# A change to a kernel

A Trainium2 kernel in Tile. Each change is traced through the code before it is run; then its result is given, and at the end why.

## The inputs

From the reference program:

~~~python
D_MODEL = 1024
BATCH = 1
SEQ = 256
DEPTH = 2
HEAD_DIM = 64
GROUP_W = D_MODEL // 4
MIX_W = 4 * GROUP_W
DIFF_HEADS = GROUP_W // HEAD_DIM
DIFF_QK_DIM = HEAD_DIM // 2
CONV_W = GROUP_W
CONV_KERNEL = 31
GMLP_HEADS = GROUP_W // HEAD_DIM
GMLP_W = GROUP_W
CHUNK = 128
FOX_HEADS = GROUP_W // HEAD_DIM
FOX_W = GROUP_W
D_FF = ((8 * D_MODEL // 3 + 127) // 128) * 128
Q_BLOCK = 128
N_MOD = 9
EPS = 1e-6
NEG_INF = -1e30
DIFF_Q0 = 0
DIFF_K0 = DIFF_Q0 + DIFF_HEADS * 2 * DIFF_QK_DIM
DIFF_V0 = DIFF_K0 + DIFF_HEADS * 2 * DIFF_QK_DIM
CONV0 = DIFF_V0 + DIFF_HEADS * HEAD_DIM
GMLP0 = CONV0 + 2 * CONV_W
FOX_Q0 = GMLP0 + 2 * GMLP_W
FOX_K0 = FOX_Q0 + FOX_W
FOX_V0 = FOX_K0 + FOX_W
FOX_F0 = FOX_V0 + FOX_W
IN_COLS = FOX_F0 + FOX_HEADS
DIL_GROUPS = ((128, 1), (512, 4), (2048, 16))
HEADS_PER_DIL_GROUP = 4
N_HEADS_A = HEADS_PER_DIL_GROUP * len(DIL_GROUPS)
N_HEADS_B = 6
N_HEADS_C = 6
N_HEADS = N_HEADS_A + N_HEADS_B + N_HEADS_C
MIX_WIDTH = N_HEADS * HEAD_DIM
def setup_inputs(seed=0):
    out = dict(first_inputs(seed))
    for name, value in second_inputs(seed + 1).items():
        if name != "x":
            out[name + "_2"] = value
    return out
def setup_inputs(seed=0):
    import zlib
    import numpy as np
    out = dict(_drawn_inputs(seed))
    spreads = {}
    factors = {'diff_qk_g': 7.763,
     'diff_out_g': 5.028,
     'conv_b': 7.022,
     'conv_norm_g': 5.49,
     'conv_norm_b': 8.0,
     'gmlp_norm_g': 8.0,
     'gmlp_norm_b': 8.0,
     'gmlp_bs': 3.074,
     'fox_qk_g': 8.0}
    for name, (base, spread) in spreads.items():
        noise = np.random.default_rng([zlib.crc32(name.encode()), seed]).standard_normal(out[name].shape)
        drawn = base * np.exp(spread * noise) if base else spread * noise
        out[name] = jnp.asarray(drawn.astype(out[name].dtype))
    for name, factor in factors.items():
        out[name] = (out[name] * factor).astype(out[name].dtype)
    return out
~~~

## The kernel

This version passes the check below. Parts that the changes do not touch are left out, as marked.

~~~python
import math
from contextlib import ExitStack
import concourse.bass as bass
from concourse import mybir
from concourse._compat import with_exitstack
F = mybir.dt.float32
R = mybir.dt.float32r
AF = mybir.ActivationFunctionType
OP = mybir.AluOpType
AX = mybir.AxisListType
P = 128
D = 1024
S = 256
L = 2
DFF = 2816
DFF2 = 4096
NFB = DFF // 256
KT = D // P
NEG = -1e30
EPS = 1e-6
FFN_BLOCKS = [[(256 * b, 256), (DFF + 256 * b, 256)] for b in range(NFB)]
MIX_BLOCKS = [[(768, 512)], [(2304, 260)], [(1792, 512)], [(0, 512)], [(1280, 512)], [(512, 256)]]
MIX_OUT = [3, 2, 1, 0]
GROUPS = [2, 0, 1]
QKV_BLOCKS = [[(1536 * t + 512 * g, 512)] for g in GROUPS for t in range(3)]
GATE_BLOCKS = [[(4608 + 512 * i, 512)] for i in range(6)]
UP_BLOCKS = [[(512 * b, 512)] for b in range(8)]
ADA_ORDER = [v for i in range(3) for v in (3 * i + 1, 3 * i, 3 * i + 2)]
def width(block):
    return sum(n for _, n in block)
def in_sizes(blocks):
    return [2 * width(b) for b in blocks for _ in range(4)]
def out_sizes(k):
    return [1024] * (k // P)
def packed(sizes):
    at, where = 0, {}
    for name, n in sizes:
        where[name] = (at, n)
        at += n
    return where, at
COLS, NCOLS = packed([
    ("c", 8), ("norm_g", 48), ("ada_b", 144), ("norm_mix_2", 16), ("norm_mlp_2", 16), ("diff_qk_g", 4),
    ("diff_out_g", 2), ("conv_w", 124), ("conv_b", 4), ("conv_norm_g", 4), ("conv_norm_b", 4), ("gmlp_bs", 8),
    ("fox_qk_g", 4), ("fox_fb", 8), ("diff_lambda", 256)])
CON, NCON = packed([
    ("ident", 128), ("ones", 128), ("causal", 256), ("dil", 768), ("strict", 384), ("tail", 128), ("head", 128),
    ("cos", 32), ("sin", 32), ("pair", 128)])
TABLES = {
    AF.Exp: "natural_log_exp_and_others", AF.Ln: "natural_log_exp_and_others", AF.Silu: "silu_and_others",
    AF.Sigmoid: "sigmoid_and_others", AF.Gelu_apprx_tanh: "gelu_apprx_tanh_and_others",
}
class Plan:
    def __init__(self):
        self.clock = dict(pe=0.0, act=0.0, dve=0.0, pool=0.0, dma=0.0)
        self.written, self.read, self.mark, self.count = {}, {}, 0.0, 0
    @property
    def now(self):
        return self.clock["pe"]
    @staticmethod
    def box(ap):
        pitch = ap.ap[0][0]
        p, a = divmod(ap.offset, pitch)
        return p, p + ap.ap[0][1], a, a + 1 + sum(s * (n - 1) for s, n in ap.ap[1:])
    @staticmethod
    def meet(a, b):
        return a[0] < b[1] and b[0] < a[1] and a[2] < b[3] and b[2] < a[3]
    def stamps(self, table, ap):
        box = self.box(ap)
        return [stamp for b, stamp in table.get(ap.name, ()) if self.meet(box, b)]
    def put(self, table, ap, stamp):
        box = self.box(ap)
        kept = [e for e in table.get(ap.name, ()) if not (box[0] <= e[0][0] and e[0][1] <= box[1] and box[2] <= e[0][2] and e[0][3] <= box[3]
                                                         and (table is self.written or e[1][1] == stamp[1]))]
        table[ap.name] = kept + [(box, stamp)]
    def wrote(self, ap, t, eng):
        self.put(self.written, ap, (t, eng))
    def ready(self, ap):
        return max([t for t, _ in self.stamps(self.written, ap)], default=0.0) + 0.1
    def after(self, eng, stamp):
        t, by = stamp
        if by == eng:
            return t + (0.13 if eng == "dve" else 0.0)
        return t + (0.06 if eng == "pe" else 0.2 if by == "pe" else 0.14)
    def note(self, eng, cost, outs, ins):
        self.count += 1
        t = self.clock[eng]
        for a in ins + outs:
            for stamp in self.stamps(self.written, a):
                t = max(t, self.after(eng, stamp))
        for a in outs:
            for stamp in self.stamps(self.read, a):
                t = max(t, self.after(eng, stamp))
        t += cost
        self.clock[eng] = t
        for a in ins:
            self.put(self.read, a, (t, eng))
        for a in outs:
            self.wrote(a, t, eng)
        if eng != "pe":
            self.mark = max(self.mark, t + 0.1)
class Engine:
    def __init__(self, plan, key, eng):
        self.plan, self.key, self.eng, self.table = plan, key, eng, None
    def cost(self, op, out, ins, kw):
        n = 1
        for x in out.shape[1:]:
            n *= x
        n = n / 1000
        if self.key == "pe":
            if op == "transpose":
                return 0.11
            if ins[0].dtype == R:
                return 0.4219 * n
            return max(1.675 * n, 0.218)
        if self.key == "act":
            aps = sum(isinstance(kw.get(x), bass.AP) for x in ("scale", "bias", "accum_out"))
            return 0.05 + 0.88 * n + 0.093 * aps
        if self.key == "pool":
            return 0.47 if op == "tensor_tensor" else 0.16 if n < 0.1 else 0.1 + 3.0 * n
        if op == "reciprocal":
            return 0.07 + 6.4 * n
        if op == "scalar_tensor_tensor":
            return 0.13 + 1.04 * n
        if op == "bn_stats":
            return 0.34
        if op == "tensor_reduce":
            return 0.07 + 1.04 * ins[0].shape[1] * (ins[0].shape[2] if len(ins[0].shape) > 2 else 1) / 1000
        if op in ("tensor_scalar", "tensor_copy"):
            return 0.13 + (1.04 if str(ins[0].space) == bass.MemoryType.PSUM else 0.52) * n
        return 0.07 + 1.04 * n
    def __getattr__(self, op):
        fn = getattr(self.eng, op)
        def call(*args, **kw):
            if self.key == "act" and op == "activation":
                table = TABLES.get(args[2])
                if table not in (None, self.table):
                    self.eng.preload_act_table_set(table)
                    self.table = table
                    self.plan.note("act", 1.28, [], [])
            aps = [a for a in list(args) + list(kw.values()) if isinstance(a, bass.AP)]
            out = aps[0]
            outs = [out] + ([kw["accum_out"]] if isinstance(kw.get("accum_out"), bass.AP) else [])
            ins = [a for a in aps[1:] if a is not kw.get("accum_out")]
            self.plan.note(self.key, self.cost(op, out, ins, kw), outs, ins)
            return fn(*args, **kw)
        return call
class Ring:
    def __init__(self, pool, tag, n):
        self.pool, self.tag, self.n, self.free, self.count = pool, tag, n, n, 0
    def take(self, shape, dt=F):
        assert self.free > 0, self.tag
        self.free -= 1
        self.count += 1
        return self.pool.tile(shape, dt, name=f"{self.tag}{self.count}", tag=self.tag, bufs=self.n)
    def put(self, n=1):
        self.free += n
        assert self.free <= self.n, self.tag
    def has(self, n):
        return self.free >= n
class Background:
    def __init__(self, plan, width):
        self.plan, self.urgent, self.rest, self.width = plan, [], [], width
    def add(self, gen, urgent=False, due=0.0):
        e = [gen, due, self.urgent if urgent else self.rest]
        e[2].append(e)
        return e
    def step(self, e):
        self.plan.mark, n = 0.0, self.plan.count
        try:
            next(e[0])
            e[1] = max(e[1], self.plan.mark)
        except StopIteration:
            e[2].remove(e)
            e[2] = None
            return True
        return self.plan.count > n
    def tick(self):
        n = 0
        for e in self.urgent + self.rest[: self.width]:
            if e[2] is not None and e[1] <= self.plan.now:
                n += self.step(e)
        return n
    def idle(self):
        due = [e[1] for e in self.urgent + self.rest[: self.width] if e[1] > self.plan.now]
        self.plan.clock["pe"] = min(due + [self.plan.now + 0.2])
@with_exitstack
def two_blocks(ctx: ExitStack, tc, w, out, dbg=None, stages=99):
    nc = tc.nc
    pool = ctx.enter_context(tc.tile_pool(name="sb", bufs=1))
    psum = ctx.enter_context(tc.tile_pool(name="ps", bufs=1, space=bass.MemoryType.PSUM))
    ctx.enter_context(tc.manual_schedule())
    NRAW, NBASE, NMOST, NARENA, SPARE = 8, 18, 16, 40, 6
    SKEW = 8
    TAPS = 4
    APART = 3
    EARLY = 4
    FIRST = [1, 2, 4, 6, 8]
    WHOLE = (3, 5)
    plan = Plan()
    pe, ve, sc_, gp = (Engine(plan, k, e) for k, e in (("pe", nc.tensor), ("dve", nc.vector), ("act", nc.scalar), ("pool", nc.gpsimd)))
    arena = Ring(pool, "c4", NARENA)
    evr = Ring(pool, "ev", 4)
    smr = Ring(pool, "sm", 8)
    dlr = Ring(pool, "dl", 2)
    psr = Ring(psum, "bank", 8)
    bg = Background(plan, 4)
    serial = [0]
    def name(x):
        serial[0] += 1
        return f"{x}{serial[0]}"
    def stat(n=1):
        return pool.tile([P, 16], F, name=name("st"), tag="st", bufs=32)[:, :n]
    mine = dict(held=0, quota=3)
    def aux_free(n=1):
        return psr.free - max(0, mine["quota"] - mine["held"]) >= n
    def aux(shape=(P, 512)):
        return psr.take(list(shape))
    def room(n=1):
        return arena.free - max(0, NBASE - st["held"]) >= n
    def until(cond):
        while not cond():
            yield
    def ripe(*aps):
        return until(lambda: all(plan.ready(a) <= plan.now + 0.1 for a in aps))
    def wait(cond, what):
        n = 0
        while not cond():
            pump()
            if not bg.tick():
                bg.idle()
            flush()
            n += 1
            assert n < 20000, (what, st, arena.free, psr.free, mine, smr.free, dlr.free, evr.free, describe())
    def describe():
        o = []
        for e in bg.urgent + bg.rest:
            g, names = e[0], []
            while g is not None and hasattr(g, "gi_frame") and g.gi_frame:
                names.append((g.__name__, g.gi_frame.f_lineno))
                g = g.gi_yieldfrom
            o.append(names)
        return o
    def drain(entries):
        n = 0
        while True:
            left = [e for e in entries if e[2] is not None]
            if not left:
                return
            pump()
            moved = bg.tick()
            for e in left:
                if e[2] is bg.rest and e not in bg.rest[: bg.width] and e[1] <= plan.now:
                    moved += bg.step(e)
            if not moved:
                bg.idle()
            flush()
            n += 1
            assert n < 20000, (st, plan.clock, arena.free, psr.free, mine, smr.free, dlr.free, evr.free, describe(), [e[1] for e in bg.urgent + bg.rest])
    units = []
    def add(nm, l, sizes, whole=lambda i: False):
        at = 0
        for i, n in enumerate(sizes):
            units.append((w[nm][l, at * P:(at + n) * P].rearrange("(p n) -> p n", p=P), n, "whole" if whole(i) else None))
            at += n
    parts = []
    for l in range(L):
        for i in range(3):
            at = len(units)
            if i == 1:
                add("w_in", l, in_sizes(MIX_BLOCKS), lambda i: i // 4 in WHOLE)
                add("w_out", l, out_sizes(D), lambda i: True)
            else:
                add(f"ffn{i // 2 + 1}_w_in", l, in_sizes(FFN_BLOCKS))
                add(f"ffn{i // 2 + 1}_w_out", l, out_sizes(DFF))
            parts.append(units[at:])
    units.clear()
    for l in range(L):
        at = len(units)
        add("w_in_2", l, in_sizes(QKV_BLOCKS + GATE_BLOCKS))
        in_, units[at:] = units[at:], []
        units += in_[:4 * len(QKV_BLOCKS)]
        for i, (nm, k) in enumerate((("w_out_a_2", 256), ("w_out_b_2", 384), ("w_out_c_2", 384))):
            units += in_[4 * len(QKV_BLOCKS) + 8 * i:][:8]
            add(nm, l, out_sizes(k))
        add("w_o_2", l, out_sizes(D))
        add("w_up_2", l, in_sizes(UP_BLOCKS))
        add("w_down_2", l, out_sizes(DFF2))
    def modulation(l, *vs):
        return [(w["ada_w"][l, at * P:(at + 1024) * P].rearrange("(p n) -> p n", p=P), 1024, (l, v, k))
                for v in vs for k in range(KT) for at in [(v * KT + k) * 1024]]
    stream = []
    among = {0: (modulation(0, 2, 4, 3, 5, 7, 6), 0, 50), 2: (modulation(0, 8) + modulation(1, 1, 0, 2), 10, 60),
             3: (modulation(1, 4, 3, 5, 7, 6), 8, 60), 5: (modulation(1, 8), 12, 56)}
    for part, us in enumerate(parts):
        if part == 0:
            sc0, sh0 = modulation(0, 1), modulation(0, 0)
            for c in range(4):
                stream += [u for k in (2 * c, 2 * c + 1) for u in (sc0[k], sh0[k])] + [us[4 * b + c] for b in range(EARLY)]
            us = us[4 * EARLY:]
        extra, a, b = among.get(part, ([], 0, 1))
        k = 0
        for i, u in enumerate(us):
            while k < len(extra) and k < (i - a) * len(extra) / (b - a):
                stream.append(extra[k])
                k += 1
            stream.append(u)
        stream += extra[k:]
    stream += units
    st = dict(fetch=0, conv=0, raws=0, held=0, made=0, released=0, want=0, hurry=0)
    raw_of, chunks = {}, []
    def spare(n=1):
        return arena.free >= n and (st["held"] + n <= NBASE or arena.free >= n + SPARE)
    def fetch():
        while st["fetch"] < len(stream) and st["raws"] < NRAW and spare():
            ap, n = stream[st["fetch"]][:2]
            t = arena.take([P, 1024])
            nc.sync.dma_start(t[:, :n], ap)
            begin = max(plan.clock["dma"], plan.now)
            plan.clock["dma"] = begin + n * 1.42e-3
            plan.wrote(t, plan.clock["dma"] + 2.0, "dma")
            raw_of[st["fetch"]] = t
            st["fetch"] += 1
            st["raws"] += 1
            st["held"] += 1
    def next_raw():
        del raw_of[st["conv"]]
        st["conv"] += 1
        st["raws"] -= 1
    def pump(force=False, most=None, goal=None):
        while True:
            fetch()
            i = st["conv"]
            if i >= st["fetch"] or i == most or st["made"] == goal:
                return
            ap, n, what = stream[i]
            raw = raw_of[i]
            ahead = st["made"] - st["want"]
            if not force and (st["made"] < 4 * EARLY or plan.ready(raw) > plan.now + 0.3):
                return
            if what == "whole":
                chunks.append((raw, None))
                st["made"] += 1
                next_raw()
                continue
            if what is not None:
                if not ada_unit(raw, *what):
                    return
                arena.put()
                st["held"] -= 1
                next_raw()
                continue
            if st["made"] - st["released"] >= NMOST or not (spare(2) or (force and ahead <= 0 and arena.free >= 2)):
                return
            if not force and st["hurry"] and ahead >= 4:
                return
            late = max(plan.clock["act"], plan.clock["dve"]) - plan.now
            if not force and late > (0.5 if ahead >= 5 else 2.0 if ahead >= 3 else 4.0):
                return
            hi, lo = arena.take([P, 1024], R), arena.take([P, 1024], R)
            st["held"] += 1
            arena.put()
            sc_.copy(hi[:, :n], raw[:, :n])
            ve.tensor_tensor(lo[:, :n], raw[:, :n], hi[:, :n].bitcast(F), op=OP.subtract)
            chunks.append((hi, lo))
            st["made"] += 1
            next_raw()
    def chunk():
        i = st["want"]
        n = 0
        while len(chunks) <= i:
            pump(True, goal=min(i + 2, 4 * EARLY) if EARLY <= i < 4 * EARLY else i + 1 if i < EARLY else None)
            if len(chunks) <= i and not bg.tick():
                bg.idle()
            flush()
            n += 1
            assert n < 20000, (st, arena.free, describe())
        st["want"] += 1
        c = chunks[i]
        chunks[i] = None
        return c
    back = []
    def release(c):
        back.append(1 if c[1] is None else 2)
    def flush():
        for n in back:
            st["released"] += 1
            st["held"] -= n
            arena.put(n)
        back.clear()
    def tick():
        pump()
        bg.tick()
        flush()
    h = []
    col = pool.tile([P, NCOLS], F, name="col")
    nc.scalar.dma_start(col, w["cols"])
    for tt in range(2):
        h.append(pool.tile([P, D], F, name=f"h{tt}"))
    con = pool.tile([P, NCON], F, name="con")
    small = pool.tile([P, 2], F, name="small")
    gp.memset(small[:, 0:1], EPS)
    gp.memset(small[:, 1:2], -0.5)
    C = lambda nm, a=0, n=None: con[:, CON[nm][0] + a:CON[nm][0] + (a + n if n else CON[nm][1])]
    K = lambda nm, a=0, n=None: col[:, COLS[nm][0] + a:COLS[nm][0] + (a + n if n else COLS[nm][1])]
    ident, ones, eps = C("ident"), C("ones"), small[:, 0:1]
    ones_r = pool.tile([P, P], R, name="ones_r")
    cond = pool.tile([P, KT], F, name="cond")
    cond_row = pool.tile([P, D], F, name="cond_row")
    gains = pool.tile([P, 16], F, name="gains")
    ws = pool.tile([P, 4, P], F, name="ws")
    def layer_setup(l):
        g = gains[:, 8 * l:8 * l + 8]
        li = 0.8 - 0.6 * math.exp(-0.3 * l)
        ve.tensor_scalar(g[:, 0:1], K("diff_qk_g", 2 * l, 1), 32 ** -0.5, None, op0=OP.mult)
        ve.tensor_scalar(g[:, 1:2], K("diff_out_g", l, 1), 1.0 - li, None, op0=OP.mult)
        ve.tensor_scalar(g[:, 2:3], K("fox_qk_g", 2 * l, 1), 1.0, None, op0=OP.mult)
        ve.tensor_scalar(g[:64, 2:3], K("fox_qk_g", 2 * l, 1)[:64], 64 ** -0.5, None, op0=OP.mult)
        lv = K("diff_lambda", 128 * l, 128)
        pr, e = stat(2), stat(2)
        yield from until(lambda: evr.has(1))
        tmp = evr.take([P, 512])
        for j in range(2):
            ve.tensor_tensor(tmp[:, 32 * j:32 * j + 32], lv[:, 64 * j:64 * j + 32], lv[:, 64 * j + 32:64 * j + 64], op=OP.mult)
        ve.tensor_reduce(pr, tmp[:, :64].rearrange("p (a b) -> p a b", b=32), axis=AX.X, op=OP.add)
        evr.put()
        sc_.activation(e, pr, AF.Exp)
        ve.tensor_tensor(g[:, 3:4], e[:, 1:2], e[:, 0:1], op=OP.subtract)
        ve.tensor_scalar(g[:, 3:4], g[:, 3:4], li, None, op0=OP.subtract)
    def rpow(src, scale):
        n = src.shape[-1]
        a, b = stat(n), stat(n)
        sc_.activation(a, src, AF.Ln, scale=scale, bias=eps)
        sc_.activation(b, a, AF.Exp, scale=-0.5)
        return b
    def rpow_pool(src, scale):
        a, b = stat(1), stat(1)
        gp.tensor_scalar(a, src, scale, EPS, op0=OP.mult, op1=OP.add)
        gp.tensor_tensor(b, a, small[:, 1:2], op=OP.pow)
        return b
    ada_acc, mod_val, mod_there = {}, {}, {}
    def ada_unit(raw, l, v, kt):
        key = (l, v)
        if v % 3 != 2:
            t = mod_tile(l, v)
            ve.tensor_tensor_reduce(raw, raw, cond_row, scale=1.0, scalar=K("ada_b", 72 * l + 8 * v + kt, 1), op0=OP.mult, op1=OP.add,
                                    accum_out=t[:, kt:kt + 1])
            if kt + 1 in (FIRST if key in ((0, 0), (0, 1)) else [KT]):
                a = slice(mod_there[key], kt + 1)
                if v % 3 == 1:
                    ve.scalar_tensor_tensor(t[:, a], t[:, a], 1.0, K("norm_g", 24 * l + 8 * (v // 3) + a.start, a.stop - a.start),
                                            op0=OP.add, op1=OP.mult)
                mod_there[key] = a.stop
            return True
        if key not in ada_acc:
            if not room(3):
                return False
            ada_acc[key] = arena.take([P, D]), arena.take([P, D])
            br = ada_acc[key][1]
            nc.sync.dma_start(br[0:1], w["ada_b"][l:l + 1, v * D:(v + 1) * D])
            plan.wrote(br, plan.now + 3.0, "dma")
        acc, br = ada_acc[key]
        c = cond[:, kt:kt + 1]
        if kt == 0:
            ve.tensor_scalar(acc, raw, c, None, op0=OP.mult)
        else:
            ve.scalar_tensor_tensor(acc, raw, c, acc, op0=OP.mult, op1=OP.add)
        if kt == KT - 1:
            ve.tensor_tensor(acc[0:1], acc[0:1], br[0:1], op=OP.add)
            arena.put()
            bg.add(ada_reduce(l, v, acc), urgent=True, due=plan.ready(acc) + 2.0)
        return True
    def mod_tile(l, v):
        if (l, v) not in mod_val:
            mod_val[l, v], mod_there[l, v] = pool.tile([P, KT], F, name=f"mod{l}_{v}"), 0
        return mod_val[l, v]
    def ada_reduce(l, v, acc):
        yield from until(lambda: room(3))
        g, hi, lo = arena.take([P, D]), arena.take([P, D], R), arena.take([P, D], R)
        split(acc, hi, lo)
        arena.put()
        yield
        for hf in range(2):
            yield from until(aux_free)
            ps, s = aux(), slice(512 * hf, 512 * hf + 512)
            pe.matmul(ps, ones_r, hi[:, s], start=True, stop=False)
            pe.matmul(ps, ones_r, lo[:, s], start=False, stop=True)
            sc_.activation(g[:, s], ps, AF.Copy, scale=1.0 if v // 3 == 1 else 0.5)
            psr.put()
        arena.put(2)
        yield
        mod_val[(l, v)] = g
    class Normed:
        def __init__(self, mods=None, gain=None, keep=False, first=False):
            self.mods, self.gain, self.keep, self.first = mods, gain, keep, first
            self.e, self.xT, self.rs, self.x, self.ss = ([None, None] for _ in range(5))
            self.squares, self.halves, self.there = [0, 0], [0, 0], [[], []]
        def begin(self, tt):
            self.halves[tt] = 1
            if self.mods:
                self.square(tt)
            else:
                self.go(tt)
        def start(self, tt):
            first, self.halves[tt] = self.halves[tt] == 0, 2
            if self.mods or first:
                self.go(tt)
        def go(self, tt):
            self.e[tt] = bg.add(self.chain(tt), urgent=True, due=plan.now)
            bg.step(self.e[tt])
        def square(self, tt):
            hf = self.squares[tt]
            self.squares[tt] += 1
            if hf == 0:
                self.ss[tt] = stat(3)
            j = pool.tile([P, 512], F, name=name("junk"), tag="junk", bufs=1)
            sc_.activation(j, h[tt][:, 512 * hf:512 * hf + 512], AF.Square, accum_out=self.ss[tt][:, hf:hf + 1])
        def stats(self, tt):
            while self.squares[tt] < 2:
                self.square(tt)
            ss = self.ss[tt]
            ve.tensor_tensor(ss[:, 2:3], ss[:, 0:1], ss[:, 1:2], op=OP.add)
            self.rs[tt] = rpow_pool(ss[:, 2:3], 1.0 / D)
# ... lines 523 to 546 left out
        def finish(self, tt, k):
            wait(lambda: self.there[tt] and self.there[tt][-1] > k, "rows")
        def free(self):
            arena.put(6 if self.keep else 4)
    class Final(Normed):
        def __init__(self):
            Normed.__init__(self)
            self.g = None
        def begin(self, tt):
            if tt == 0:
                wait(room, "gains")
                self.g = arena.take([P, D])
                nc.scalar.dma_start(self.g, w["norm_final_2"][None, :].to_broadcast([P, D]))
            self.square(tt)
            self.gained(tt, 0)
        def gained(self, tt, hf):
            s = slice(512 * hf, 512 * hf + 512)
            ve.tensor_tensor(h[tt][:, s], h[tt][:, s], self.g[:, s], op=OP.mult)
        def start(self, tt):
            self.square(tt)
            self.gained(tt, 1)
            self.stats(tt)
            for hf in range(2):
                s = slice(512 * hf, 512 * hf + 512)
                if hf:
                    ve.tensor_scalar(h[tt][:, s], h[tt][:, s], self.rs[tt], None, op0=OP.mult)
                else:
                    sc_.activation(h[tt][:, s], h[tt][:, s], AF.Copy, scale=self.rs[tt])
                (nc.sync, nc.scalar)[hf].dma_start(out[tt * P:tt * P + P, s], h[tt][:, s])
    def to_xT(src, A, dst, mods=None, whole=None, there=None, have=lambda hf: True):
        hi, lo = dst
        banks = []
        def turn():
            hf = len(banks)
            yield from until(lambda: have(hf))
            yield from ripe(src[:, 512 * hf:512 * hf + 512])
            yield from until(aux_free)
            banks.append(aux((P, 4, P)))
            for j in range(4):
                k = 4 * hf + j
                pe.transpose(banks[-1][:, j], src[:, P * k:P * k + P], ident)
        yield from turn()
        B = None
        if mods:
# ... lines 591 to 593 left out
            A, B = mods[1]()
# ... lines 595 to 619 left out
    def first_xT(src, dst, mods, there):
# ... lines 621 to 633 left out
        for a in (slice(a, b) for a, b in zip([0] + FIRST, FIRST)):
            made = 0 if a.stop == 1 else 1 if a.stop == 2 else EARLY * (a.start // 2) + 2
            yield from until(lambda: mods[0](a.stop) and st["made"] >= made)
            A, B = mods[1]()
# ... lines 638 to 643 left out
    def split(src, hi, lo):
        sc_.copy(hi, src)
        ve.tensor_tensor(lo, src, hi.bitcast(F), op=OP.subtract)
    upcoming = []
    def rows_ready(tt, hf=1):
        if hf == 0:
            upcoming[0].begin(tt)
            return
        upcoming[0].start(tt)
        if tt == 1:
            upcoming.pop(0)
    def gemm_in(n_, blocks, evac):
        whole, nb = range(4), len(blocks)
        if st["want"] == 0:
            order = [(b, tt, whole[c:c + 1]) for c in whole for b in range(EARLY) for tt in range(2)]
            order += [(b, tt, whole) for b in range(EARLY, nb) for tt in range(2)]
            mine["quota"] = 8
        else:
# ... lines 662 to 697 left out
    def done_bank():
        psr.put()
        mine["held"] -= 1
    def gemm_out(nk, lhs, evac, skew, used=lambda k: None):
# ... lines 702 to 729 left out
        held = []
        apart = min(skew, APART)
        for tt in range(2):
            for i in range(skew):
# ... lines 734 to 753 left out
        def __init__(self, nk):
            self.t, self.nk, self.pend = {}, nk, {}
        def room(self, k):
            return k // 4 in self.t or room(2)
        def at(self, k):
            q = k // 4
            if q not in self.t:
                self.t[q] = (arena.take([P, 4, S], R), arena.take([P, 4, S], R))
            return self.t[q]
        def lhs(self, k, tt):
            drain(self.pend.pop(k, []))
            return tuple(t[:, k % 4, tt * P:tt * P + P] for t in self.t[k // 4])
        def used(self, k):
            if k % 4 == 3 or k == self.nk - 1:
                arena.put(2)
    def swiglu(n_, residual):
# ... lines 770 to 788 left out
        def evac(b, tt, ps):
            wait(lambda: evr.has(2), "ev")
            s, x = evr.take([P, 256]), evr.take([P, 256])
            sc_.activation(s, ps[:, :256], AF.Silu)
            ve.tensor_tensor(x, s, ps[:, 256:], op=OP.mult)
            done_bank()
            evr.put()
            hid.pend.setdefault(2 * b, []).append(bg.add(turn(b, tt, x), urgent=True, due=plan.ready(x)))
        gemm_in(n_, FFN_BLOCKS, evac)
        n_.free()
        gemm_out(2 * NFB, hid.lhs, residual, SKEW, hid.used)
    def residual_gated(key):
        def evac(tt, hf, ps):
            wait(lambda: key in mod_val and evr.has(1), "gate")
            t = evr.take([P, 512])
            hs = h[tt][:, 512 * hf:512 * hf + 512]
            ve.tensor_tensor(t, ps, mod_val[key][:, 512 * hf:512 * hf + 512], op=OP.mult)
            done_bank()
            ve.tensor_tensor(hs, hs, t, op=OP.add)
            evr.put()
            if tt == 1 and hf == 1:
                arena.put()
            rows_ready(tt, hf)
        return evac
    def residual_plain(tt, hf, ps):
        hs = h[tt][:, 512 * hf:512 * hf + 512]
        ve.tensor_tensor(hs, hs, ps, op=OP.add)
        done_bank()
        rows_ready(tt, hf)
    def dump(i):
        if dbg is not None:
            for tt in range(2):
                nc.sync.dma_start(dbg[i, tt * P:(tt + 1) * P], h[tt])
    def masked(dst, ps, mask, m, init=3e38):
        ve.tensor_tensor_reduce(dst, ps, mask, scale=-1.0, scalar=init, op0=OP.add, op1=OP.min, accum_out=m)
    def expo(x, m):
        l_ = stat(1)
        sc_.activation(x, x, AF.Exp, scale=-1.0, bias=m, accum_out=l_)
        return l_
# ... lines 828 to 857 left out
    def evac_copy(dst, src):
        if plan.clock["act"] < plan.clock["dve"]:
            sc_.copy(dst, src)
        else:
            ve.tensor_copy(dst, src)
    def transpose_p(tiles):
        for sm in tiles:
            yield from until(aux_free)
            bank = aux()
            for x in range(3):
                pe.transpose(bank[:, x * P:x * P + P], sm[:, x * P:x * P + P], ident)
            evac_copy(sm, bank[:, :384])
            psr.put()
        yield
    def times_v(o, vs, pts, first=True, last=True):
        for t, a, b in ((0, slice(0, S), slice(0, S)), (1, slice(P, S), slice(S, S + P))):
            for i in range(2):
                pe.matmul(o[64 * i:64 * i + 64, a], vs[i](t), pts[i][:, b], start=first and t == 0, stop=last and t == 1)
# ... lines 876 to 894 left out
    def mixing(l, n_, residual):
# ... lines 896 to 898 left out
        T = {"gates": 0}
        def o_dst(kt, n=1):
            t, k = oT[kt // 4], kt % 4
            return t[:, k] if n == 1 else t[:, k:k + n]
# ... lines 903 to 906 left out
        def conv_in(tt, ps):
# ... lines 908 to 913 left out
            def turn():
# ... lines 915 to 927 left out
                if T["in"] == 2:
                    yield
                    yield from conv()
            bgs["conv"].append(bg.add(turn(), urgent=True, due=plan.ready(y)))
        def conv():
            yield from until(lambda: room(1))
# ... lines 934 to 969 left out
        def layer_norm(src, dst):
            bs, mv = stat(6), stat(2)
            ve.bn_stats(bs, src)
            ve.bn_aggr(mv, bs)
            yield
            r = rpow(mv[:, 1:2], 1.0)
            yield
            ve.tensor_scalar(dst, src, mv[:, 0:1], r, op0=OP.subtract, op1=OP.mult)
        def qk_norm(ps, n, d, dst):
            yield from until(lambda: evr.has(1))
            q = evr.take([P, n * d])
            s = stat(n)
            sc_.activation(q, ps, AF.Square)
            ve.tensor_reduce(s, q.rearrange("p (n d) -> p n d", d=d), axis=AX.X, op=OP.add)
            evr.put()
            yield
            r = rpow(s, 1.0 / d)
            yield
            ve.tensor_tensor(dst, ps.rearrange("p (n d) -> p n d", d=d), r[:, :, None].to_broadcast([P, n, d]), op=OP.mult)
# ... lines 989 to 1013 left out
        def diff_v(tt, ps):
            if tt == 0:
                wait(lambda: room(1), "arena")
                T["dv"] = arena.take([P, 2, 256])
            sc_.copy(T["dv"][:, tt], ps[:, :256])
            done_bank()
            T[f"dv{tt}"] = True
# ... lines 1021 to 1054 left out
        def fox_v(tt, ps):
            if tt == 0:
                wait(lambda: room(1), "arena")
                T["fv"] = arena.take([P, 2, 256])
                T["fl"] = pool.tile([P, 2, 4], F, name=f"fl{l}")
# ... lines 1060 to 1065 left out
            sc_.activation(a, a, AF.Ln, bias=1.0)
            ve.scalar_tensor_tensor(T["fl"][:, tt], x, 0.0, a, op0=OP.min, op1=OP.subtract)
        def fox_qk(tt, ps):
            def turn():
# ... lines 1070 to 1102 left out
        def fox_pair(p):
            yield from until(lambda: T["fturn", 0][2] is None and T["fturn", 1][2] is None)
            yield from causal_pair([2 * p, 2 * p + 1], lambda i: T["fq"][0:65, i], lambda i: T["fk"][0:65, i],
                                   lambda i, t: T["fv"][:, t, 64 * i:64 * i + 64], o_dst(6 + p))
            T["fleft"] -= 1
            if T["fleft"] == 0:
                arena.put(3)
        def gmlp(tt, ps):
            if tt == 0:
                wait(lambda: room(1), "arena")
                T["uv"] = arena.take([P, 2, 512])
            sc_.activation(T["uv"][:, tt], ps, AF.Gelu_apprx_tanh)
            done_bank()
            if tt == 1:
                bgs["gmlp"].append(bg.add(spatial(), urgent=True, due=plan.ready(T["uv"])))
        def spatial():
            uv = T["uv"]
# ... lines 1120 to 1148 left out
        def evac(b, tt, ps):
            if b == 2 and tt == 0:
                ve.tensor_tensor(ws, ws, C("head")[:, None, :].to_broadcast([P, 4, P]), op=OP.mult)
            todo[b](tt, ps)
# ... lines 1153 to 1156 left out
        def lhs(k, tt):
            kt = order[k]
            if k % 2 == 0:
                drain(bgs[names[kt // 2]])
            return o_dst(kt)[:, tt * P:tt * P + P]
        gemm_out(8, lhs, residual, 4)
        arena.put(2)
    def second_layer(l, n_, n_mlp):
# ... lines 1165 to 1168 left out
        def head(t, i):
            return t[i // 8][64 * (i % 2):64 * (i % 2) + 64, (i % 8) // 2]
        def value(i, t):
            return V[i // 8][:, t, 64 * (i % 8):64 * (i % 8) + 64]
        def free_group(g):
            left[g] -= 1
            if left[g] == 0:
                arena.put(3)
        def qkv(b, tt, ps):
# ... lines 1178 to 1200 left out
            def turn():
                yield from until(aux_free)
                bank = aux((P, 4, P))
                for j in range(4):
                    pe.transpose(bank[:, j], z[:, 2 * j:2 * j + 2].rearrange("p n d -> p (n d)"), ident)
                evr.put()
                a = slice(tt * P, tt * P + P)
                if what == 0:
                    sc_.mul(dst[g][:, :, a], bank, 0.125)
                else:
                    evac_copy(dst[g][:, :, a], bank)
                psr.put()
            turns[g, what, tt] = bg.add(turn(), urgent=True, due=plan.ready(z))
        def transposed(g):
            return until(lambda: all(turns[g, i, tt][2] is None for i in range(2) for tt in range(2)))
        def out_tiles(br):
            if br not in oT:
                yield from until(lambda: room(2))
                if br not in oT:
                    oT[br] = arena.take([P, 3, S], R), arena.take([P, 3, S], R)
        def pair(g, i, br, p):
            yield from transposed(g)
            yield from out_tiles(br)
            yield from causal_pair([i, i + 1], lambda i: head(qT, i), lambda i: head(kT, i), value,
                                   (oT[br][0][:, p], oT[br][1][:, p]))
            free_group(g)
        def ready(g):
            if g == 1:
                for p in range(2):
                    done["a"].append(bg.add(dilated_pair(p)))
                    done["b"].append(bg.add(pair(1, 12 + 2 * p, "b", p)))
            if g == 2:
                for p in range(3):
                    done["c"].append(bg.add(stick_pair(p)))
                done["b"].append(bg.add(pair(2, 16, "b", 2)))
# ... lines 1236 to 1303 left out
            yield from until(lambda: aux_free(2))
            banks = [aux(), aux()]
            for u, ps in zip(us, banks):
                pe.matmul(ps[:, :S], C("tail"), u[:, :S], start=True, stop=False)
                pe.matmul(ps[:, P:S], ones, u[:, S:], start=False, stop=True)
                pe.matmul(ps[:, S:384], C("tail"), u[:, S:], start=True, stop=True)
            smr.put(2)
            yield
            for z, ps in zip(zs, banks):
                ve.tensor_tensor(z, z, ps[:, :384], op=OP.subtract)
                psr.put()
                sc_.activation(z, z, AF.Exp)
            yield
            yield from until(aux_free)
            o = aux()
            times_v(o, [lambda t, x=x: value(x, t) for x in heads], zs)
            smr.put(2)
            yield
            split(o[:, :S], oT["c"][0][:, p], oT["c"][1][:, p])
            psr.put()
            free_group(2)
        gates = {}
        def gate(b, tt, ps):
            if tt == 0:
                wait(lambda: room(1), "arena")
                gates[b] = arena.take([P, 2, 512])
            sc_.activation(gates[b][:, tt], ps, AF.Copy, scale=n_.rs[tt])
            done_bank()
        gemm_in(n_, QKV_BLOCKS, qkv)
        wait(lambda: room(2), "arena")
        merged = [arena.take([P, D]) for _ in range(2)]
        mT = [None, None]
        there, halves = [[], []], [0, 0]
        def turn(tt):
            st["hurry"] += 1
            yield from until(lambda: room(2))
            mT[tt] = arena.take([P, KT, P], R), arena.take([P, KT, P], R)
            yield from to_xT(merged[tt], None, mT[tt], there=there[tt], have=lambda hf: halves[tt] > hf)
            arena.put()
            st["hurry"] -= 1
        for bi, br in enumerate("abc"):
            gemm_in(n_, GATE_BLOCKS[2 * bi:2 * bi + 2], lambda b, tt, ps: gate(2 * bi + b, tt, ps))
            if bi == 2:
                n_.free()
            drain(done[br])
            for j in range(2):
                g = gates[2 * bi + j]
                sc_.activation(g, g, AF.Sigmoid)
            def y_evac(tt, hf, ps):
                m = merged[tt][:, 512 * hf:512 * hf + 512]
                if bi == 0:
                    ve.tensor_tensor(m, ps, gates[hf][:, tt], op=OP.mult)
                else:
                    wait(lambda: evr.has(1), "ev")
                    t = evr.take([P, 512])
                    ve.tensor_tensor(t, ps, gates[2 * bi + hf][:, tt], op=OP.mult)
                    ve.tensor_tensor(m, m, t, op=OP.add)
                    evr.put()
                done_bank()
                if bi == 2:
                    halves[tt] += 1
                if bi == 2 and hf == 0:
                    bg.add(turn(tt), urgent=True, due=plan.ready(m))
            nk = 2 if bi == 0 else 3
            gemm_out(nk, lambda k, tt: tuple(t[:, k, tt * P:tt * P + P] for t in oT[br]), y_evac, nk)
            arena.put(4)
        def lhs(k, tt):
            wait(lambda: len(there[tt]) > k // 4, "merged")
            return tuple(t[:, k] for t in mT[tt])
        gemm_out(8, lhs, residual_plain, 8)
        arena.put(4)
        dump(6 + 2 * l)
        if 7 + 2 * l >= stages:
            return False
        mlp(l, n_mlp)
        dump(7 + 2 * l)
        return 8 + 2 * l < stages
    def mlp(l, n_):
        hid = Hidden(32)
        def turn(b, tt, x):
            yield from until(aux_free)
            ps = aux((P, 4, P))
            for j in range(4):
                pe.transpose(ps[:, j], x[:, j * P:j * P + P], ident)
            evr.put()
            yield from until(lambda: hid.room(4 * b))
            hi, lo = hid.at(4 * b)
            a = slice(tt * P, tt * P + P)
            split(ps, hi[:, :, a], lo[:, :, a])
            psr.put()
        def evac(b, tt, ps):
            wait(lambda: evr.has(1), "ev")
            x = evr.take([P, 512])
            sc_.activation(x, ps, AF.Relu, scale=n_.rs[tt])
            done_bank()
            ve.tensor_tensor(x, x, x, op=OP.mult)
            hid.pend.setdefault(4 * b, []).append(bg.add(turn(b, tt, x), urgent=True, due=plan.ready(x)))
        gemm_in(n_, UP_BLOCKS, evac)
        n_.free()
        gemm_out(32, hid.lhs, residual_plain, SKEW, hid.used)
    norms = []
    for l in range(L):
        for i in range(3):
            norms.append(Normed(mods=((l, 3 * i + 1), (l, 3 * i)), keep=i == 1, first=not norms))
    for l in range(L):
        norms.append(Normed(gain=K("norm_mix_2", 8 * l, 8)))
        norms.append(Normed(gain=K("norm_mlp_2", 8 * l, 8)))
    upcoming += norms + [Final()]
    at = CON["causal"][0]
    def rows_in(tt):
        begin = max(plan.clock["dma"], plan.now)
        nc.sync.dma_start(h[tt], w["x"][tt * P:(tt + 1) * P])
        plan.clock["dma"] = begin + 1.45
        plan.wrote(h[tt], plan.clock["dma"] + 2.0, "dma")
        if tt == 0:
            nc.sync.dma_start(con[:, :at], w["const"][:, :at])
            plan.clock["dma"] += 0.4
            plan.wrote(con, plan.clock["dma"] + 2.0, "dma")
        def begins():
            yield from until(lambda: plan.ready(h[tt]) <= plan.now + 1.0)
            rows_ready(tt)
        bg.add(begins(), urgent=True)
    nc.scalar.dma_start(cond_row, w["c"].to_broadcast([P, D]))
    plan.clock["dma"] = 2.5
    plan.wrote(cond_row, 5.0, "dma")
    for tt in range(2):
        rows_in(tt)
    sc_.activation(cond_row, cond_row, AF.Silu)
    sc_.activation(cond, K("c"), AF.Silu)
    def late():
        yield from until(lambda: plan.now > 60.0)
        sc_.copy(ones_r, ones)
        nc.scalar.dma_start(con[:, at:], w["const"][:, at:])
    def begin(cond):
        while not cond():
            if not bg.tick():
                bg.idle()
    begin(lambda: all(len(norms[0].there[tt]) == 2 for tt in range(2)))
    pump(True, 4)
    begin(lambda: all(len(norms[0].there[tt]) == 3 for tt in range(2)))
    setup = [bg.add(late())]
    setup += [bg.add(layer_setup(l), due=60.0) for l in range(L)]
    def program():
        for l in range(L):
            for i in range(3):
                n_ = norms[3 * l + i]
                res = residual_gated((l, 3 * i + 2))
                if i == 1:
                    drain(setup)
                    mixing(l, n_, res)
                else:
                    swiglu(n_, res)
                dump(3 * l + i)
                if 3 * l + i + 1 >= stages:
                    return False
        for l in range(L):
            if not second_layer(l, norms[6 + 2 * l], norms[7 + 2 * l]):
                return False
        return True
    program()
def _lay(inputs):
    import numpy as np
    def lay_in(wt, blocks):
        parts = []
        for block in blocks:
            cols = np.concatenate([wt[:, a:a + n] for a, n in block], 1) if len(block) > 1 else wt[:, block[0][0]:block[0][0] + block[0][1]]
            parts.append(cols.reshape(4, 2, P, -1).transpose(0, 2, 1, 3).reshape(-1))
        return np.concatenate(parts)
    def lay_out(wt):
        return wt.reshape(-1)
    g = {k: np.asarray(v) for k, v in inputs.items()}
    a = {}
    each = lambda name, f: np.stack([f(g[name][l]) for l in range(L)])
    a["x"] = g["x"].reshape(S, D)
    a["c"] = g["c"].reshape(1, D)
    a["ada_w"] = each("ada_w", lambda t: np.concatenate([lay_out(m if v % 3 == 2 else m.T) for v in range(9) for m in [t[:, v * D:(v + 1) * D]]]))
    a["ada_b"] = g["ada_b"]
    for n in ("ffn1", "ffn2"):
        a[n + "_w_in"] = each(n + "_w_in", lambda t: lay_in(t, FFN_BLOCKS))
        a[n + "_w_out"] = each(n + "_w_out", lay_out)
    a["w_in"] = each("w_in", lambda t: lay_in(t, MIX_BLOCKS))
    a["w_out"] = each("w_out", lambda t: lay_out(np.concatenate([t[256 * p:256 * p + 256] for p in MIX_OUT])))
    a["w_in_2"] = each("w_in_2", lambda t: lay_in(t, QKV_BLOCKS + GATE_BLOCKS))
    for n in ("w_out_a_2", "w_out_b_2", "w_out_c_2", "w_o_2", "w_down_2"):
        a[n] = each(n, lay_out)
    a["w_up_2"] = each("w_up_2", lambda t: lay_in(t, UP_BLOCKS))
    a["norm_final_2"] = g["norm_final_2"]
    a["gmlp_ws"] = np.ascontiguousarray(g["gmlp_ws"].transpose(0, 3, 1, 2))
    a["gmlp_rows"] = np.stack([g["gmlp_norm_g"], g["gmlp_norm_b"]], 1)
    f32 = np.float32
    cols = np.zeros((P, NCOLS), f32)
    def put(name, t):
        at, n = COLS[name]
        cols[:, at:at + n] = t.reshape(P, n)
    feat = lambda t: t.reshape(-1, P).T
    put("c", feat(g["c"]))
    for n in ("norm_g", "ada_b", "norm_mix_2", "norm_mlp_2", "conv_b", "conv_norm_g", "conv_norm_b"):
        put(n, feat(g[n]))
    put("diff_qk_g", np.tile(g["diff_qk_g"].reshape(4, 32), (1, 4)).T)
    put("diff_out_g", np.tile(g["diff_out_g"], (1, 2)).T)
    put("conv_w", g["conv_w"].reshape(L, 31, 2, P).transpose(3, 0, 2, 1))
    put("gmlp_bs", g["gmlp_bs"].transpose(2, 0, 1))
    fox = np.ones((P, 4), f32)
    fox[:64] = g["fox_qk_g"].reshape(4, 64).T
    put("fox_qk_g", fox)
    put("fox_fb", np.tile(g["fox_fb"].reshape(1, 8), (P, 1)))
    put("diff_lambda", np.tile(g["diff_lambda"].reshape(1, 256), (P, 1)))
    a["cols"] = cols
    con = np.zeros((P, NCON), f32)
    def const(name, t):
        at, n = CON[name]
        con[:, at:at + n] = t
    i, j = np.arange(P)[:, None], np.arange(P)[None, :]
    no = lambda m: np.where(m, f32(0), f32(NEG))
    tri = no(j <= i)
    const("ident", (i == j))
    const("ones", 1.0)
    const("causal", np.concatenate([np.zeros((P, P), f32), tri], 1))
    dil = [no(j >= i), tri]
    for d in (4, 16):
        dil += [no((i - j) % d == 0), no(((i - j) % d == 0) & (j <= i))]
    const("dil", np.concatenate(dil, 1))
    strict = no(i < j)
    const("strict", np.concatenate([strict, np.zeros((P, P), f32), strict], 1))
    const("tail", (i >= j))
    const("head", (i <= j))
    inv = np.exp(f32(-math.log(500000.0)) * np.arange(0, 16, 2, dtype=f32) / f32(16)).astype(f32)
    ang = (np.arange(S, dtype=f32)[:, None] * inv[None, :]).astype(f32)
    cs, sn = np.cos(ang).astype(f32), np.sin(ang).astype(f32)
    both = lambda p, q: np.concatenate([p, q], 1).reshape(2, P, 16).transpose(1, 0, 2).reshape(P, 32)
    const("cos", both(cs, cs))
    const("sin", both(-sn, sn))
    const("pair", np.where((i // 64) == (j // 64), f32(1 / 64), f32(0)))
    a["const"] = con
    return {k: np.ascontiguousarray(v) for k, v in a.items()}
def kernel(**inputs):
    import concourse.bacc as _bacc
    import concourse.tile as _tile
    from concourse.bass_utils import run_bass_kernel_spmd as _run
    nc = _bacc.Bacc("TRN2", target_bir_lowering=False, num_devices=1, dynamic_dma_scratch_size=1024)
    arrays, args = {}, {}
    for name, a in _lay(inputs).items():
        arrays[f"in_{name}_dram"] = a
        args[name] = nc.dram_tensor(f"in_{name}_dram", a.shape, mybir.dt.from_np(a.dtype), kind="ExternalInput").ap()
    out = nc.dram_tensor("out_0_dram", (S, D), F, kind="ExternalOutput").ap()
    with _tile.TileContext(nc) as tc:
        two_blocks(tc, args, out)
    r = _run(nc, [arrays], core_ids=[0])
    return r.results[0]["out_0_dram"].reshape(1, S, D)
~~~

## The check

Each version is built for the chip and then run in the instruction-level simulator with its race detector on. The run must end, and the outputs must be finite and agree with the reference within bounds. A version can fail by a data race, a semaphore race, a deadlock, NaN or inf, wrong values, a read of memory that it has not written, or a refusal by the build. The simulator fills memory that was never written with NaN and refuses most reads of bytes that still belong to an earlier tile. Tile gives a tile its slot at its first write; tiles of one tag take their slots in the order in which the code first writes them, while other ready work may be reordered; a deadlock over slots is found when the kernel is built.

## Change 1, to the kernel above

~~~diff
--- before.py
+++ after.py
@@ -110,7 +110,7 @@
             if op == "transpose":
                 return 0.11
             if ins[0].dtype == R:
-                return 0.4219 * n
+                return 0.4428 * n
             return max(1.675 * n, 0.218)
         if self.key == "act":
             aps = sum(isinstance(kw.get(x), bass.AP) for x in ("scale", "bias", "accum_out"))
@@ -289,7 +289,7 @@
         return [(w["ada_w"][l, at * P:(at + 1024) * P].rearrange("(p n) -> p n", p=P), 1024, (l, v, k))
                 for v in vs for k in range(KT) for at in [(v * KT + k) * 1024]]
     stream = []
-    among = {0: (modulation(0, 2, 4, 3, 5, 7, 6), 0, 50), 2: (modulation(0, 8) + modulation(1, 1, 0, 2), 10, 60),
+    among = {0: (modulation(0, 2, 4, 3, 5, 7, 6), 4, 50), 2: (modulation(0, 8) + modulation(1, 1, 0, 2), 10, 60),
              3: (modulation(1, 4, 3, 5, 7, 6), 8, 60), 5: (modulation(1, 8), 12, 56)}
     for part, us in enumerate(parts):
         if part == 0:
@@ -368,7 +368,7 @@
         i = st["want"]
         n = 0
         while len(chunks) <= i:
-            pump(True, goal=min(i + 2, 4 * EARLY) if EARLY <= i < 4 * EARLY else i + 1 if i < EARLY else None)
+            pump(True, goal=i + 3 if 3 * EARLY <= i < 4 * EARLY else i + 2 if EARLY <= i < 3 * EARLY else i + 1 if i < EARLY else None)
             if len(chunks) <= i and not bg.tick():
                 bg.idle()
             flush()
@@ -1431,7 +1431,7 @@
     sc_.activation(cond_row, cond_row, AF.Silu)
     sc_.activation(cond, K("c"), AF.Silu)
     def late():
-        yield from until(lambda: plan.now > 60.0)
+        yield from until(lambda: plan.now > 150.0)
         sc_.copy(ones_r, ones)
         nc.scalar.dma_start(con[:, at:], w["const"][:, at:])
     def begin(cond):
@@ -1442,7 +1442,7 @@
     pump(True, 4)
     begin(lambda: all(len(norms[0].there[tt]) == 3 for tt in range(2)))
     setup = [bg.add(late())]
-    setup += [bg.add(layer_setup(l), due=60.0) for l in range(L)]
+    setup += [bg.add(layer_setup(l), due=150.0) for l in range(L)]
     def program():
         for l in range(L):
             for i in range(3):
~~~

### Trace

1. The hunks, in order.
- `Engine.cost`: the planner's price of a float32r matmul goes from 0.4219 to 0.4428 per 1000 columns. It changes no operand, only the emission order that the plan decides and, in `evac_copy`, which engine copies.
- `among[0]`: the 48 modulation units of part 0 spread over unit indices 4..50 instead of 0..50. This touches `stream`, the "c4" arena and the time of `ada_unit`.
- `chunk()`: the goal of the forced pump becomes i+3 for i = 12..15 and i+2 for i = 4..11.
- `late()`: `ones_r` and the second part of `con` are written after plan time 150 instead of 60.
- `layer_setup`: due 150 instead of 60; it writes `gains`.

2. Price. A 512-column matmul goes from 0.216 to 0.227. `note` only moves clocks, and Tile orders real accesses by their emitted dependencies. This alone changes no value. Likely closed: `return fn(*args, **kw)` passes the operands on unaltered, and only the emission order moves.

3. Stream. `us` has 44 + 22 = 66 units, less 16 early ones, so 50. The inner loop inserts while `k < (i - 4) * 48 / 46`.
- i = 0..4: none.
- i = 5: bound 1.04, so k = 0 and 1.
- i = 10: bound 6.26, seven inserted so far.
- i = 11: bound 7.30, the eighth.
- i = 49: bound 46.96, 47 inserted; `stream += extra[k:]` adds the last.

No unit is lost. All eight units of (0,2) now sit before `us[11]`, which is chunk 3 of FFN block 6.

4. Goal. Can `made` step past the goal, so that the equality never holds? `chunk` pumps only while `len(chunks) <= i`, so `made` is at most i, and it rises by one per loop pass. At i = 12 the goal is 15; at i = 15 it is 18. The `NMOST` test, at 16 unreleased, merely returns, with chunk i already made by then. Units beyond 16 forced early still wait on their DMAs by dependency. This closes on `st["made"] == goal`.

5. Late constants. Who reads `con[:, at:]` and `gains`? The printed readers are in mixing and the second layer, and `drain(setup)` precedes `mixing`. If the plan clock is below 150 there, `idle` advances it, so that drain ends. `ident` and `ones` lie before `causal` and come with `rows_in`. These reads close on `drain(setup)`.

6. `ones_r` has a different reader: `pe.matmul(ps, ones_r, hi[:, s], start=True, stop=False)` in `ada_reduce`. Its only printed writer is `sc_.copy(ones_r, ones)` in `late`. `ada_reduce` waits on `room(3)` and `aux_free`, never on the late entry. Can the reduce of (0,2) be emitted before plan time 150?

7. Plan clock. The early stream is 16 units of 1024 (1.45 each) and 16 of 512 (0.73 each), about 35 on DMA after about 6 of start, so it has arrived near 43. The inner GEMM lines are left out; from hi/lo on both sides, three products are taken: 8 k-tiles × 2 row tiles × 3 × 0.227, about 10.9 per block. Four early blocks then end near 55 to 65.

Chunk 3 of block 6 is wanted about 2.4 blocks later, near 80 to 90. Units are converted strictly in stream order, so kt = 7 of (0,2) is handled before that chunk. At that moment `bg.add(ada_reduce(l, v, acc), urgent=True, due=plan.ready(acc) + 2.0)` queues the reduce, due below about 100. Even four products per tile would leave it near 120.

8. Could the resource waits hold it beyond 150? In the arena, 18 of 40 are reserved, four go to xT, and about eight to hidden tiles at block 7, with few accumulators; `room(3)` has slack. For banks, `aux_free` with quota 8 could never hold, since free minus (8 − held) is at most zero. But `evac` needs two of four "ev" tiles, and one is returned only by the transposing turn (body left out); blocks 4 onward can drain only if that turn gets an auxiliary bank, presumably after the quota falls. The reduce can take one too. The residual's wait for `mod_val` comes later, in `gemm_out`, and does not delay the reduce.

9. So around plan time 90 to 110 the builder emits a matmul with stationary operand `ones_r` ahead of the copy that fills it. The dependency that Tile derives for this read cannot point to a later write; the later copy becomes a write after that read. With the former threshold of 60 the copy came first. The read meets unwritten bytes, which the simulator fills with NaN.

10. Weighing: the price, the stream spread, the goal and the other late constants close. The `ones_r` read precedes its write on the estimated schedule by some 40 µs or more. The forecast is a failure first met as a read of never-written memory.

Verdict before the run: it reads memory that it has not written, or goes out of bounds (chance of passing: 7 in 100).

### Result

The version read memory that it had not written, or went out of bounds.

~~~text
RuntimeError: Attempt to read data for sbuf tensor ones_r_71 (id: 11) accessed memory that's uninitialized
~~~

## Trying a fix

Steps 6 to 9 found this fault. The message's `ones_r_71` is the tile `ones_r`, read uninitialized by `ada_reduce` before `late` fills it past plan time 150. Only that copy needs an emission order ahead of every reduce; its source `ones` already arrives with the first part of `con`.

~~~diff
--- before.py
+++ after.py
@@ -1433,5 +1433,4 @@
     def late():
         yield from until(lambda: plan.now > 150.0)
-        sc_.copy(ones_r, ones)
         nc.scalar.dma_start(con[:, at:], w["const"][:, at:])
     def begin(cond):
@@ -1442,4 +1441,5 @@
     pump(True, 4)
     begin(lambda: all(len(norms[0].there[tt]) == 3 for tt in range(2)))
+    sc_.copy(ones_r, ones)
     setup = [bg.add(late())]
     setup += [bg.add(layer_setup(l), due=150.0) for l in range(L)]
~~~

The copy now precedes `program()`, and the printed schedule queues the (0,2) reduce only during it. The DMA that brings `ones` is emitted by `rows_in(0)`, so the source is written too. No tile or bank is added; a 128-column scalar copy shifts the planned clocks slightly. Left-out readers of `gains` or `con[:, at:]` before `drain(setup)`, or a resource stall under the new spread, remain small risks that the first fault could have hidden. Chance of passing: 90 in 100.

The patched version passed the check.

The run confirms the cure in the simulator: the copy is now emitted ahead of `program()`, so writer precedes reader without a plan-time threshold. The patched version was not run on a chip. It gives up only the postponement of `ones_r`; the DMA of `con[:, at:]` and `layer_setup` stay at 150, though no run tested them alone. A wait in `ada_reduce` for the `late()` entry should also order the two; no run tried it.

## Why change 1 failed

A read emitted before the tile's first write is not made to wait by that write: Tile derives order from the accesses as emitted, so the later copy merely follows the read. Before the change, plan time 60 protected these lines. The eighth unit of (0,2) was then the 48th of the stream, which put the reduce's due time at 79 or later. No wait in the generator stood behind that margin. A chip would be harmed too: the matmul would multiply by whatever the bytes held, and `mod_val` gates the residual.

The trace in hindsight. Steps 6 and 9 decided it: step 6 found the reader that no drain covers, and step 9 drew the order.

Step 7 is false in "16 of 512 (0.73 each)" and "about 35 on DMA": `in_sizes` gives 2 × 512 = 1024 columns per FFN unit, so all 32 early units cost about 1.454 each, 46.5 in total. "Arrived near 43" should be at least about 52 on the DMA clock, 54 with the added 2.0. The margin below 150 shrinks by at least about 11 and survives.

The block times in step 7 and the bank and "ev" reasoning in step 8 rested on left-out lines. The first result settles that resource waits did not hold the read past the copy. The pass of the patched version shows no second fault behind it.

To carry over. When a setup write is postponed by a plan-time threshold, list every reader of that tile and check that each is emitted after the write, by the order of the code or by a wait for the writer; a drain before one consumer does not cover a background generator that may run earlier.
